# A change to a kernel

A Trainium2 kernel in raw Bass. Each change is traced through the code before it is run; then its result is given, and at the end why.

## The inputs

From the reference program:

~~~python
D_MODEL = 1024
BATCH = 1
SEQ = 512
DEPTH = 2
DEC_BATCH = 8
DEC_SEQ = 1
PAST_LEN = 1024
PAGE_SIZE = 128
HEAD_DIM = 64
D_MIX = D_MODEL
SB_HEADS = D_MIX // (4 * HEAD_DIM)
RET_HEADS = D_MIX // (4 * HEAD_DIM)
NSA_HEADS = D_MIX // (2 * HEAD_DIM)
NSA_KV = NSA_HEADS // 4
NSA_REP = NSA_HEADS // NSA_KV
D_SB = SB_HEADS * HEAD_DIM
D_RET = RET_HEADS * HEAD_DIM
D_NSA = NSA_HEADS * HEAD_DIM
D_NSA_KV = NSA_KV * HEAD_DIM
D_FF = 4 * D_MODEL
ROPE_THETA = 500000.0
ROT_DIM = HEAD_DIM // 4
RET_THETA = 10000.0
RET_CHUNK = 128
Q_BLOCK = 128
BLK_CMP = 32
BLK_SEL = 64
TOP_N = 16
WINDOW = 512
FORCE_SCORE = 1.0e4
NEG = -1.0e30
EPS = 1e-6
kernel_name = 'hymba_style_sb_retention_nsa_decoder_step'
~~~

The reference program's inputs, by name, type and shape:

~~~text
x_prompt: float32 [1, 512, 1024]
x_sample: float32 [8, 1, 1024]
cache_sb_k: float32 [2, 80, 128, 4, 64]
cache_sb_v: float32 [2, 80, 128, 4, 64]
cache_cmp_k: float32 [2, 80, 128, 2, 64]
cache_cmp_v: float32 [2, 80, 128, 2, 64]
cache_slc_k: float32 [2, 80, 128, 2, 64]
cache_slc_v: float32 [2, 80, 128, 2, 64]
state_win_k: float32 [2, 8, 512, 2, 64]
state_win_v: float32 [2, 8, 512, 2, 64]
state_ret: float32 [2, 8, 4, 64, 64]
page_table: int32 [8, 8]
norm1_g: float32 [2, 1024]
w_in: float32 [2, 1024, 3096]
nsa_q_norm: float32 [2, 64]
nsa_k_norm: float32 [2, 3, 64]
cmp_pos_k: float32 [2, 32, 64]
cmp_pos_v: float32 [2, 32, 64]
cmp_w_k: float32 [2, 64, 64]
cmp_w_v: float32 [2, 64, 64]
w_out: float32 [2, 1024, 1024]
norm2_g: float32 [2, 1024]
w_up: float32 [2, 1024, 4096]
w_down: float32 [2, 4096, 1024]
~~~

## The kernel

This version passes the check below. Parts that the changes do not touch are left out, as marked.

~~~python
import math
from contextlib import ExitStack
import numpy as np
import concourse.bass as bass
from concourse import mybir
F32 = mybir.dt.float32
BF16 = mybir.dt.bfloat16
I32 = mybir.dt.int32
ALU = mybir.AluOpType
ACT = mybir.ActivationFunctionType
AXX = mybir.AxisListType.X
P = 128
D = 1024
KD = D // P
SEQ, NB, DEPTH = 512, 8, 2
PAST, PAGE, NPAGE = 1024, 128, 8
HD = 64
TILES = SEQ // P + 1
# ... lines 19 to 23 left out
N_IN = 3096
SB_Q, SB_K, SB_V = 0, 256, 512
R_Q, R_K, R_V, R_G = 768, 1024, 1280, 1536
N_Q, C_K, C_V, S_K, S_V, W_K, W_V, N_G = 1792, 2304, 2432, 2560, 2688, 2816, 2944, 3072
# ... lines 28 to 31 left out
IT_WIN, IT_KW, IT_K, IT_VW, IT_V, IT_MIX, N_ITEMS = 0, 6, 7, 15, 16, 24, 42
# ... lines 33 to 37 left out
CONST_COLS = [("ident", 128), ("neg_ones", 128), ("neg_suffix", 128), ("neg_later", 128), ("ret_mask", 128),
              ("cos_r", TILES * 32), ("sin_r", TILES * 32), ("cos_n", TILES * 8), ("sin_n", TILES * 8),
              ("decay", TILES * 8), ("gam_last", 4), ("gam_one", 2), ("blk_ind", 4), ("blk_ind32", 32), ("sub_row", 1), ("grp", 64),
# ... lines 41 to 47 left out
N_CONST = _at
N_KEEP = CONST_AT["sb_neg"][0]
# ... lines 50 to 56 stand in the diff
        s, w = CONST_AT[name]
        c[:, s:s + w] = np.asarray(a, np.float32).reshape(P, w)
# ... lines 59 to 85 left out
    put("sub_row", (i % 16)[:, None])
# ... lines 87 to 101 left out
def rows(t):
    return P if t < 4 else NB
def cols(t):
    return slice(t * P, t * P + rows(t))
class Decoder:
# ... lines 107 to 114 left out
        self.ring = sb("ring", [P, SLOTS, SLOT])
# ... lines 116 to 129 left out
        self.gates = sb("gates", [P, TILES, 24])
        self.pos8_k = sb("pos8_k", [P, 8, HD])
        self.pos8_v = sb("pos8_v", [P, 8, HD])
        self.mapped = self.pos8_k[:].rearrange("p i d -> p (i d)")
# ... lines 134 to 141 left out
        self.pages = sb("pages", [P, NB], I32)
        self.row_f = sb("row_f", [P, NB])
        self.row_0 = sb("row_0", [P, 1])
        self.row_i = sb("row_i", [P, NB], mybir.dt.uint32)
        self.ps = ctx.enter_context(nc.psum_tensor("ps", [P, 8, 512], F32))
        self.psf = self.ps[:].rearrange("p b n -> p (b n)")
        self.proj = self.big[:, 0:TILES * N_IN].rearrange("p (t n) -> p t n", n=N_IN)
# ... lines 149 to 151 left out
        self.ttf = self.tt[:].rearrange("p j t -> p (j t)")
# ... lines 153 to 159 left out
        self.small_ready = new("small_ready")
        self.gain_ready = new("norm1_gain_ready")
        self.tables_ready = new("tables_ready")
# ... lines 163 to 173 left out
    def sem(self, name):
        return self.free_sems.pop(0)
    def c(self, name):
        s, w = CONST_AT[name]
        return self.cst[:, s:s + w]
# ... lines 179 to 192 left out
    def slot(self, i):
        return self.ring[:, i % SLOTS, :]
    def issue_until(self, sp, l, last):
        while self.issued < min(last, N_ITEMS):
# ... lines 197 to 203 left out
            dst, a = self.slot(i), self.ins
# ... lines 205 to 226 left out
    def load_w_in(self, sp, i, lay, ready):
        c = CHUNKS[i]
        src = self.ins["w_in"][lay, :, c * 512:(c + 1) * 512].rearrange("o (k p) n -> p (o k) n", p=P)
        sp.dma_start(self.slot(i).rearrange("p (k n) -> p k n", k=KD), src).then_inc(ready, 16)
# ... lines 231 to 234 left out
    def gather(self, pool, i):
# ... lines 236 to 239 left out
        for kind, (cache, off, w) in enumerate((("sb", 0, 256), ("slc", 2048, 128))):
            src = self.ins[f"cache_{cache}_{kv}"].rearrange("l n (s i) h d -> (l n s) (i h d)", s=16)
            pool.indirect_dma_start(out=self.slot(i)[:, off:off + 8 * w], out_offset=None, in_=src,
# ... lines 243 to 250 stand in the diff
        pool.indirect_dma_start(out=self.cmp_buffer(i), out_offset=None, in_=src,
                                in_offset=bass.IndirectOffsetOnAxis(ap=self.row_i[:, b:b + 1], axis=0)
                                ).then_inc(self.cmp_gathered[i % CMP_BUFS], 16)
    def program(self):
        nc = self.nc
        self.n_pool = self.ins["cache_sb_k"].shape[1]
# ... lines 257 to 270 left out
    def setup(self):
        nc, a = self.nc, self.ins
        first, x_ready = self.sem("first_consts"), [self.sem(f"x{t}_ready") for t in range(TILES)]
# ... lines 274 to 276 left out
        turned_of = lambda t, j: self.ps[:, 2 * (t % 2) + j, :].rearrange("p (k n) -> p k n", k=4)[:, :, 0:rows(t)]
        with nc.Block(no_gpsimd_drain=True) as block:
            @block.sync
            def _(sp):
                sp.dma_start(self.cst[:, 0:N_FIRST], self.consts[:, 0:N_FIRST]).then_inc(first, 16)
# ... lines 282 to 285 left out
                sp.dma_start(self.cst[:, N_FIRST:N_KEEP], self.consts[:, N_FIRST:N_KEEP]).then_inc(self.tables_ready, 16)
# ... lines 287 to 289 left out
            def _(act):
                self.load_gain(act, bass.ds(0, 1))
                act.preload_act_table_set("natural_log_exp_and_others")
                for t in range(TILES):
                    act.wait_ge(x_turned, t + 1)
                    act.activation(self.x_fm[:, 0:4, cols(t)], turned_of(t, 0), ACT.Copy).then_inc(low, 1)
# ... lines 296 to 300 left out
            def _(dve):
# ... lines 302 to 315 left out
            def _(pe):
                pe.wait_ge(first, 16)
# ... lines 318 to 334 left out
    def finish(self):
# ... lines 336 to 338 left out
        with nc.Block(no_gpsimd_drain=True) as block:
            @block.tensor
            def _(pe):
                for t in range(TILES):
# ... lines 343 to 345 left out
                    for k in range(KD):
                        ins = pe.transpose(self.ps[0:rows(t), 2 * (t % 2) + k // 4, (k % 4) * P:(k % 4 + 1) * P],
# ... lines 348 to 350 left out
            def _(act):
                for t in range(TILES):
                    act.wait_ge(turned, t + 1)
                    act.activation(y[0:rows(t), t, 0:512], self.ps[0:rows(t), 2 * (t % 2), :], ACT.Copy
                                   ).then_inc(low, 1)
            @block.vector
            def _(dve):
                for t in range(TILES):
                    dve.wait_ge(turned, t + 1)
                    dve.tensor_copy(y[0:rows(t), t, 512:1024], self.ps[0:rows(t), 2 * (t % 2) + 1, :]
                                    ).then_inc(high, 1)
            @block.sync
            def _(sp):
                for t in range(TILES):
# ... lines 365 to 367 left out
                    sp.dma_start(dst, y[0:rows(t), t, :]).then_inc(stored, 16)
# ... lines 369 to 371 left out
        def link(instr):
            n[0] += 1
            instr.then_inc(chain, 1)
            eng.wait_ge(chain, n[0])
# ... lines 376 to 390 left out
    def project(self):
        nc, l, pj = self.nc, self.l, self.proj
        plain_mm, plain_copied = self.sem("proj_plain_mm"), self.sem("proj_plain_copied")
        m_a, m_b, m_c, m_e, m_f, m_g = (self.sem("pm_" + n) for n in ("p1", "p2", "p6", "p7", "p4", "p3"))
        n_1, n_2, n_3 = self.sem("pm_snap1"), self.sem("pm_snap2"), self.sem("pm_snap3")
        s_ready, t_ready = self.sem("pm_sums"), self.sem("pm_x_sums")
        e11, e21, e12, e22 = (self.sem("pm_" + n) for n in ("c11", "c21", "c12", "c22"))
        back_done, out_ready = self.sem("proj_turned_back"), self.sem("proj_out")
        tail_mm, tail_read = self.sem("proj_tail_mm"), self.sem("proj_tail_copied")
        turned, t_copied = self.sem("qk_turned"), self.sem("qk_copied")
# ... lines 401 to 414 stand in the diff
        n1_v, n1_rt, n1_tmp = (self.scr[:, i * TOK:(i + 1) * TOK] for i in range(3))
        stage = self.scr[:, 2880:3200]
        NP = 12
        halves = (slice(0, H), slice(H, TOK))
        h0, h1 = halves
        lo, hi, LO, HI = (lambda k: 2 * k), (lambda k: 2 * k + 1), slice(0, 8, 2), slice(1, 8, 2)
        four = lambda x: x.rearrange("p (k n) -> p k n", k=4)
        x_sum = [four(self.ttf[:, 2080:3120]), four(self.ttf[:, 3120:4160]),
# ... lines 423 to 430 left out
        for c in range(6):
            self.freed[c] = ((m_f, 2 * c + 1), (s_ready, 4 * (2 * c + 1))) if c + SLOTS <= IT_KW else ()
        def weights(p):
            return self.slot(p // 2).rearrange("p (k j h n) -> p k j h n", k=KD, j=2, h=2)[:, :, p % 2]
# ... lines 435 to 437 left out
        rsv = rs.rearrange("p (t h) -> p t h", t=TILES)
# ... lines 439 to 445 stand in the diff
        tk = [self.scr[:, 2464 + 48 * i:2512 + 48 * i] for i in range(4)]
        def kview(t, n):
            return pj[0:n, t, C_K:N_G].rearrange("p (c x) -> p c x", c=3)[:, :, 0:P].rearrange(
                "p c (g d) -> p c g d", g=2)
        with nc.Block(no_gpsimd_drain=True) as block:
            @block.sync
            def _(sp):
# ... lines 453 to 457 left out
                sp.wait_ge(self.small_ready, self.n_small)
            @block.tensor
            def _(pe):
                ident = self.c("ident")
                n_turns = 0
                def turn_qk():
                    nonlocal n_turns
                    t, second = divmod(n_turns, 2)
                    n = rows(t)
                    pe.wait_ge(c_map_copied, 2)
# ... lines 468 to 477 left out
                def turn_ret(t):
                    n = rows(t)
# ... lines 480 to 486 left out
                def turn_back(u):
# ... lines 488 to 500 left out
                    for t in range(4 if only_sample(u) else 0, TILES):
# ... lines 502 to 509 stand in the diff
                        if i == NB:
                            pe.wait_ge(c_pool_copied, 1)
                        at = P + 32 * (i % NB)
                        pe.matmul(self.ps[:, 7, at:at + 32], c_sum[i % 8], self.c("blk_ind32"), start=True, stop=True,
                                  skip_group_check=True).then_inc(c_pooled, 1)
# ... lines 515 to 526 left out
                def p4_p3(p):
# ... lines 528 to 532 left out
                    ins.then_inc(m_f, 1)
                    pe.wait_ge(e22, p)
                    pe.wait_ge(s_ready, 4 * p)
# ... lines 536 to 549 left out
                for p in range(1, NP):
# ... lines 551 to 558 left out
                    if p in QK_TURNS:
                        turn_qk()
                    p2(p)
                    if p in QK_TURNS:
                        turn_qk()
                    if p == TAIL_AT + 1:
                        pe.wait_ge(tail_read, 1)
                        pe.transpose(self.ps[:, 7, 384:512], tail_fm, ident).then_inc(tail_mm, 1)
                    if p == MAP_AT:
                        pe.wait_ge(c_pool_copied, 2)
                        pe.matmul(self.ps[:, 7, P:3 * P], self.phi_k[:], c_pl[:, 0:256], start=True, stop=True,
                                  skip_group_check=True).then_inc(c_mapped, 1)
                    if p >= 2:
# ... lines 572 to 579 stand in the diff
                        pe.wait_ge(t_ready, 4)
                    for k in range(4):
# ... lines 582 to 590 left out
                    if p in QK_TURNS:
# ... lines 592 to 595 left out
                                        skip_group_check=True)
                    ins.then_inc(m_e, 1)
# ... lines 598 to 605 stand in the diff
                            ins = pe.matmul(self.ps[:, 7, P + half * P:2 * P + half * P],
                                            c_pl[:, 256 + half * P:256 + (half + 1) * P], self.phi_v[:], start=True, stop=True,
                                            skip_group_check=True)
                        ins.then_inc(c_mapped, 1)
                    if p == TAIL_AT:
                        pe.wait_ge(self.small_ready, self.n_small)
# ... lines 612 to 629 left out
            def _(act):
                n_turns = 0
                def copy_qk():
                    nonlocal n_turns
                    t, second = divmod(n_turns, 2)
                    n = rows(t)
                    act.wait_ge(turned, n_turns + 1)
                    src = self.ps[:, 7, P:4 * P].rearrange("p (j n) -> p j n", j=3)[:, :, 0:n]
                    if second:
                        act.activation(self.tt[:, T_NQ + 3, cols(t)], src[:, 0, :], ACT.Copy, scale=HD ** -0.5)
                        act.activation(self.tt[:, T_SK:T_SK + 2, cols(t)], src[:, 1:3, :], ACT.Copy).then_inc(t_copied, 1)
                    else:
                        act.activation(self.tt[:, T_NQ:T_NQ + 3, cols(t)], src, ACT.Copy, scale=HD ** -0.5
                                       ).then_inc(t_copied, 1)
                    n_turns += 1
                def copy_ret(t):
                    n = rows(t)
                    act.wait_ge(turned, 2 * TILES + t + 1)
                    src = self.ps[:, 2 * (t % 2), :].rearrange("p (j n) -> p j n", j=4)[:, :, 0:n]
                    act.activation(self.tt[:, T_RQ:T_RQ + 4, cols(t)], src, ACT.Copy).then_inc(t_copied, 1)
# ... lines 650 to 655 stand in the diff
                        if (c == 3 and f >= 2) or (c == 4 and f < 2):
                            r0 = 2 * (f % 2)
                            dst = pj[0:n, tiles, N_Q + r0 * P:N_Q + (r0 + 2) * P].rearrange(
                                "p t (r g d) -> p t r g d", r=2, g=2)[:, :, :, g, :]
                            src = src.rearrange("p t (r d) -> p t r d", r=2)
                        else:
                            c0 = {3: R_G, 4: C_K - 2 * P}.get(c, c * 512) + f * P
                            dst = pj[0:n, tiles, c0:c0 + P]
                        ins = act.activation(dst, src, ACT.Copy)
                    ins.then_inc(out_ready, 1)
                def snap(p, summed, u, h, done):
                    act.wait_ge(summed, p)
                    act.activation(fm(u)[:, h], bank(p, 0), ACT.Copy, scale=q_scale(p)).then_inc(done, 1)
                def head_squares(t):
                    n = rows(t)
                    if t >= 2:
                        act.wait_ge(sq_summed, t - 1)
# ... lines 673 to 685 stand in the diff
                    act.activation(n1_rt[:, hx], n1_v[:, hx], ACT.Ln).then_inc(n1_root, 1)
                    act.wait_ge(n1_root, 2 * x + 1)
                    act.activation(n1_rt[:, hx], n1_rt[:, hx], ACT.Exp, scale=-0.5).then_inc(n1_root, 1)
                for x in range(2):
                    act.wait_ge(plain_mm, x + 1)
                    act.activation(fm(x).rearrange("p (x n) -> p x n", x=2), self.ps[:, 2 * x:2 * x + 2, 0:H], ACT.Copy
                                   ).then_inc(plain_copied, 1)
                for p in range(1, NP + 1):
# ... lines 694 to 697 left out
                    if p == NORM_AT:
                        act.wait_ge(var_ready, 1)
                        act.activation(rs, ms, ACT.Ln).then_inc(root, 1)
                        act.wait_ge(root, 1)
                        act.activation(rs, rs, ACT.Exp, scale=-0.5).then_inc(root, 1)
                    if p in QK_TURNS:
                        copy_qk()
                        copy_qk()
                    if p == MAP_AT:
                        act.wait_ge(c_mapped, 1)
                        act.activation(self.mapped[:, 0:256], self.ps[:, 7, P:3 * P], ACT.Copy).then_inc(c_map_copied, 1)
                    if p >= 2:
                        act.wait_ge(m_f, p - 1)
                        act.activation(fm(2 * p - 1)[:, h0], bank(p - 1, 0), ACT.Copy, scale=q_scale(p - 1)).then_inc(e21, 1)
                    if p in QK_TURNS:
                        copy_qk()
                    if p == TAIL_AT + 1:
                        act.wait_ge(tail_mm, 2)
                        act.activation(pj[:, 0:4, N_G:N_IN],
                                       self.ps[:, 7, 384:512].rearrange("p (t n) -> p t n", t=4)[:, :, 0:24], ACT.Copy
                                       ).then_inc(tail_read, 1)
                        act.wait_ge(tail_read, 2)
                    if p == SQUARES_AT:
# ... lines 721 to 729 stand in the diff
                        copy_ret(0)
                        copy_ret(1)
                    take_back(2 * p - 2)
                    if p in QK_TURNS:
                        copy_qk()
                    if p == SQUARES_AT:
                        head_squares(2)
                    if p < NP:
# ... lines 738 to 746 stand in the diff
                    if p == TAIL_AT:
                        act.wait_ge(tail_mm, 1)
# ... lines 749 to 764 stand in the diff
            def _(dve):
                link = self.linker(dve, "proj_dve_chain")
# ... lines 767 to 776 left out
                for x in range(2):
# ... lines 778 to 783 left out
                    dve.wait_ge(n1_r, x + 1)
                    for k in range(KD):
# ... lines 786 to 801 stand in the diff
                    dve.tensor_tensor(w_sum[0], w[:, LO, 1, :], w[:, HI, 1, :], ALU.add).then_inc(s_ready, 1)
                    dve.tensor_tensor(w_sum[2], w[:, LO, 0, :], w[:, LO, 1, :], ALU.subtract).then_inc(s_ready, 1)
                    dve.wait_ge(s_ready, 4 * p - 3)
                    dve.tensor_tensor(w_sum[1], w_sum[0], w[:, LO, 0, :], ALU.subtract).then_inc(s_ready, 1)
                def sum_4(p):
                    if p >= 2:
                        dve.wait_ge(m_g, p - 1)
                    dve.wait_ge(s_ready, 4 * p - 1)
                    dve.tensor_tensor(w_sum[3], weights(p)[:, HI, 0, :], w_sum[1], ALU.subtract).then_inc(s_ready, 1)
                def combine(p, u, h, x, done):
                    out, scale = fm(u)[:, h], q_scale(p)
                    if scale == 1.0:
                        dve.tensor_tensor(out, out, bank(p, x), ALU.add).then_inc(done, 1)
# ... lines 815 to 822 stand in the diff
                        dve.tensor_reduce(c_sum[i % 8], self.cmp_buffer(i).rearrange("p (i n) -> p n i", i=8), AXX, ALU.add
                                          ).then_inc(c_summed, 1)
                def head_sums():
                    for t in range(TILES):
                        n = rows(t)
                        dve.wait_ge(sq_made, t + 1)
                        dve.tensor_reduce(msv[0:n, t, 0:8], sq_q[t % 2][0:n], AXX, ALU.add)
                        dve.tensor_reduce(msv[0:n, t, 8:14], sq_k[t % 2][0:n], AXX, ALU.add).then_inc(sq_summed, 1)
                    dve.wait_ge(sq_summed, TILES)
# ... lines 832 to 837 left out
                def queries(t):
                    n = rows(t)
                    q = pj[0:n, t, N_Q:N_Q + 512].rearrange("p (h d) -> p h d", d=HD)
                    link(dve.tensor_tensor(q, q, rsv[0:n, t, 0:8].unsqueeze(2).broadcast_to([n, 8, HD]), ALU.mult))
                    link(dve.tensor_tensor(q, q, self.gq[0:n].unsqueeze(1).broadcast_to([n, 8, HD]), ALU.mult))
                    self.rope(dve, link, q, 8, cosn[0:n, t, :].unsqueeze(1).broadcast_to([n, 8, 8]),
# ... lines 844 to 856 stand in the diff
                    x = pj[0:n, t, R_Q:R_V].rearrange("p (h d) -> p h d", d=HD)
                    self.rope(dve, link, x, 32, cosr[0:n, t, :].unsqueeze(1).broadcast_to([n, 8, 32]),
                              sinr[0:n, t, :].unsqueeze(1).broadcast_to([n, 8, 32]),
                              [q[0:n].rearrange("p (h d) -> p h d", h=8) for q in t_ret], [n, 8])
                    dve.tensor_copy(self.spare[0:n, 1152 + t:1153 + t], self.c("sub_row")[0:n]).then_inc(roped, 1)
# ... lines 862 to 865 left out
                dve.tensor_tensor(x_sum[1], x[:, HI, h1], x_sum[0], ALU.subtract).then_inc(t_ready, 1)
                sums_123(1)
# ... lines 868 to 873 stand in the diff
                        dve.wait_ge(n_1, p)
                        combine(p, 2 * p, h0, 1, e11)
# ... lines 876 to 880 left out
                    if p == 1:
                        dve.tensor_copy(self.ident_b[:], self.c("ident"))
# ... lines 883 to 915 stand in the diff
                dec = self.c("decay").rearrange("p (t x) -> p t x", t=TILES)
                cosn = self.c("cos_n").rearrange("p (t x) -> p t x", t=TILES)
                sinn = self.c("sin_n").rearrange("p (t x) -> p t x", t=TILES)
                pool.wait_ge(rows_ready, 1)
                for i in range(CMP_BUFS):
                    self.gather_cmp(pool, i)
                pool.wait_ge(self.small_ready, self.n_small)
                for i in range(C_ITEMS):
                    pool.wait_ge(self.cmp_gathered[i % CMP_BUFS], 16 * (i // CMP_BUFS + 1))
# ... lines 925 to 928 left out
                    if i >= 1 and i - 1 + CMP_BUFS < C_ITEMS:
                        pool.wait_ge(c_summed, i)
                        self.gather_cmp(pool, i - 1 + CMP_BUFS)
                pool.wait_ge(rs_ready, 1)
                pool.wait_ge(self.tables_ready, 16)
                for t in range(TILES):
                    n = rows(t)
# ... lines 936 to 945 left out
                for t in range(TILES):
                    n = rows(t)
                    pool.wait_ge(roped, t + 1)
# ... lines 949 to 959 stand in the diff
                 (stage, self.consts[:, N_KEEP:N_CONST]),
# ... lines 961 to 963 left out
        loads += [(self.pages[16 * j:16 * (j + 1), :],
# ... lines 965 to 975 left out
        with self.nc.allow_non_contiguous_dma("small gains"):
            for dst, src in loads:
                sp.dma_start(dst, src).then_inc(self.small_ready, 16)
        self.n_small = 16 * len(loads)
# ... lines 980 to 983 left out
    def store_heads(self, sp):
        o, l, pj = self.outs, self.l, self.proj
# ... lines 986 to 995 left out
    def stick_breaking_and_retention(self):
        nc, pj, o, a = self.nc, self.proj, self.outs, self.ins
        lay = bass.ds(self.l, 1)
        kv_mm, kv_read, st_ready = (self.sem(s) for s in ("ret_kv_mm", "ret_kv_summed", "ret_state"))
        s_ready, masked, pv_done, o_taken = (self.sem(s) for s in ("ret_inner", "ret_masked", "ret_pv", "ret_out_read"))
# ... lines 1001 to 1007 left out
        weighted, pooled, p_copied, mapped = (self.sem(s) for s in ("cp_weighted", "cp_pooled", "cp_copied",
# ... lines 1009 to 1011 left out
        slot = self.slot(IT_K + 1)
# ... lines 1013 to 1037 left out
        with nc.Block(no_gpsimd_drain=True) as block:
            @block.tensor
            def _(pe):
# ... lines 1041 to 1059 left out
                def ret_scores(h):
# ... lines 1061 to 1066 left out
                    ins.then_inc(s_ready, 1)
# ... lines 1068 to 1121 left out
                pe.matmul(self.ps[0:16, 6, P:2 * P], pl[:, 16:32], self.phi_v[:], start=True, stop=True,
                          skip_group_check=True).then_inc(mapped, 1)
# ... lines 1124 to 1157 left out
            def _(act):
                def softplus(h):
# ... lines 1160 to 1163 left out
                    act.activation(e, e, ACT.Exp, scale=-1.0).then_inc(e_ready, 1)
                    act.wait_ge(e_ready, h + 1)
                    act.activation(e, e, ACT.Ln, bias=1.0).then_inc(ln_ready, 1)
                def weights(h):
                    l = lbuf[h % 2]
                    act.wait_ge(log_ready, h + 1)
                    act.activation(l, l, ACT.Exp).then_inc(w_ready, 1)
                def copy_turned(h):
                    act.wait_ge(w_turned, h + 1)
                    act.activation(ebuf[h % 2], sb_z[h % 2], ACT.Copy).then_inc(wt_copied, 1)
                def take_sb_output(x):
                    act.wait_ge(sb_done, 2 * x + 2)
                    act.activation(pj[:, 2 * x:2 * x + 2, SB_Q:SB_Q + 256],
                                   self.ps[:, 6, :].rearrange("p (a n) -> p a n", a=2), ACT.Copy).then_inc(sb_o_read, 1)
# ... lines 1178 to 1191 left out
                act.activation(r, var, ACT.Ln).then_inc(root, 1)
                act.wait_ge(root, 1)
                act.activation(r, r, ACT.Exp, scale=-0.5).then_inc(root, 1)
                act.wait_ge(s_var_ready, 1)
                act.activation(s_r, s_var, ACT.Ln).then_inc(s_root, 1)
                act.wait_ge(s_root, 1)
                act.activation(s_r, s_r, ACT.Exp, scale=-0.5).then_inc(s_root, 1)
                take_sb_output(1)
            @block.vector
            def _(dve):
# ... lines 1202 to 1217 left out
                def mask_inner(h):
                    dve.wait_ge(s_ready, h + 1)
# ... lines 1220 to 1251 left out
                dve.wait_ge(mapped, 1)
# ... lines 1253 to 1313 left out
            def _(sp):
# ... lines 1315 to 1317 left out
                sp.dma_start(s_g, self.gates[0:NB, 4, :]).then_inc(v_stored, 16)
# ... lines 1319 to 1350 left out
            def _(pool):
# ... lines 1352 to 1369 left out
    def sparse_attention(self):
        nc, l = self.nc, self.l
        prompt, sample = self.prompt_sparse(), self.sample_cached()
        def in_turn(eng, name):
            a, b = prompt[name](eng), sample[name](eng)
            step, live = 0, [a, b]
# ... lines 1376 to 1381 left out
        with nc.Block(no_gpsimd_drain=True) as block:
            @block.sync
            def _(sp):
# ... lines 1385 to 1390 left out
            def _(pe):
                in_turn(pe, "pe")
            @block.scalar
            def _(act):
                in_turn(act, "act")
            @block.vector
            def _(dve):
                in_turn(dve, "dve")
            @block.gpsimd
            def _(pool):
                for _ in sample["pool"](pool):
                    pass
    def prompt_sparse(self):
        pj = self.proj
# ... lines 1405 to 1426 left out
        slot = lambda u, g: (2 * u + g) % 4
# ... lines 1428 to 1451 left out
        def turn(pe, w, g):
            qt, br, _ = pairs[w]
# ... lines 1454 to 1498 left out
        def act_steps(act):
            def exp(u, g):
# ... lines 1501 to 1509 left out
                if br == 0:
                    act.activation(pr[:, 0:P], pr[:, 0:P], ACT.Exp).then_inc(exp_done, 2)
                else:
                    act.activation(pr[:, 0:nk], bank(u, g)[:, 0:nk], ACT.Exp, bias=nmax[slot(u, g)],
                                   accum_out=rsum[:, slot(u, g):slot(u, g) + 1]).then_inc(exp_done, 1)
            def scale(w, g):
# ... lines 1516 to 1521 left out
                act.activation(pr, pr, ACT.Copy, scale=rcp[:, k:k + 1]).then_inc(normed, 1)
            def copy(w, g):
# ... lines 1524 to 1530 left out
                if br == 0:
                    act.activation(ptc[n % 2], turn_bank(0)[:, 0:P], ACT.Copy).then_inc(copied, 2)
# ... lines 1533 to 1604 left out
    def sample_cached(self):
        pj, ident = self.proj, self.c("ident")
        sem = self.sem
# ... lines 1608 to 1674 left out
        def pe_steps(pe):
# ... lines 1676 to 1760 left out
            for step in range(2 * NB):
# ... lines 1762 to 1764 left out
                last = step == 2 * NB - 1
# ... lines 1766 to 1785 left out
        def copy_keys(eng, u):
# ... lines 1787 to 1791 left out
            else:
                eng.activation(kt[1], self.ps[:, 7, :], ACT.Copy).then_inc(copied[1], 1)
# ... lines 1794 to 1911 left out
        def act_steps(act):
# ... lines 1913 to 1921 left out
            act.activation(esb, esb, ACT.Exp, scale=-1.0).then_inc(e_r, 1)
            yield
            act.wait_ge(e_r, 1)
            act.activation(esb, esb, ACT.Ln, bias=1.0).then_inc(ln_r, 1)
            act.wait_ge(cmax, 1)
            act.activation(pcmp, pcmp, ACT.Exp, bias=sm(1), accum_out=sm(5)).then_inc(cexp, 1)
            yield
            act.wait_ge(w_max, 1)
            act.activation(pwin, pwin, ACT.Exp, bias=sm(3), accum_out=sm(11)).then_inc(w_exp, 1)
            yield
            act.wait_ge(s_max, 1)
            act.activation(pslc, pslc, ACT.Exp, bias=sm(9), accum_out=sm(14)).then_inc(s_exp, 1)
# ... lines 1934 to 1936 left out
            act.activation(sb_fill, z.rearrange("p (i b h) -> p b i h", i=8, b=NB), ACT.Exp).then_inc(w_r, 1)
# ... lines 1938 to 1974 left out
    def mix_and_mlp(self):
        nc, l, pj = self.nc, self.l, self.proj
        sem = self.sem
        turned, t_copied, s_placed = sem("op_turned"), sem("op_copied"), sem("op_sample_placed")
        m_a, m_b, m_c, m_e, m_f, m_g = (sem("mx_" + n) for n in ("p1", "p2", "p6", "p7", "p4", "p3"))
        n_1, n_2, n_3 = sem("mx_snap1"), sem("mx_snap2"), sem("mx_snap3")
        s_ready, e11, e21, e12, e22 = (sem("mx_" + n) for n in ("sums", "c11", "c21", "c12", "c22"))
# ... lines 1982 to 1992 left out
        for item in range(IT_MIX, N_ITEMS):
            last = 2 * (item - IT_MIX) + 2
# ... lines 1995 to 2015 left out
        def moving(u):
            kind, q, _ = units[u]
# ... lines 2018 to 2024 left out
        with nc.Block(no_gpsimd_drain=True) as block:
            @block.sync
            def _(sp):
# ... lines 2028 to 2043 left out
            def _(pe):
# ... lines 2045 to 2083 left out
                def p4_p3(u):
# ... lines 2085 to 2089 left out
                    ins.then_inc(m_f, 1)
                    pe.wait_ge(e22, u + 1)
                    pe.wait_ge(s_ready, 4 * u + 4)
# ... lines 2093 to 2096 left out
                for u in range(N + 1):
# ... lines 2098 to 2111 left out
                    if u < N:
# ... lines 2113 to 2118 left out
                        pe.wait_ge(s_ready, 4 * u + 3)
# ... lines 2120 to 2152 left out
            def _(pool):
# ... lines 2154 to 2200 left out
            def _(act):
                for x in range(2):
                    act.activation(self.xtv[:, x, 0:SEQ].rearrange("p (a n) -> p a n", a=2),
                                   pj[:, 2 * x:2 * x + 2, SB_Q:SB_Q + 256], ACT.Copy).then_inc(t_copied, 1)
                for t in range(4):
                    act.wait_ge(turned, t + 1)
                    act.activation(self.xtv[:, 2:4, cols(t)], self.ps[:, t, 0:256].rearrange("p (k n) -> p k n", k=2),
                                   ACT.Copy).then_inc(t_copied, 1)
# ... lines 2209 to 2212 left out
                def snap(u, j, summed, taken, done):
# ... lines 2214 to 2218 left out
                    act.activation(tmp(u, j), bank(u, 0), ACT.Copy).then_inc(done, 1)
                def square(u, j, f, h, made, n):
                    kind, q, i = units[u]
                    act.wait_ge(made, n)
                    act.activation(hid[q % 2][:, f, h], tmp(u, j), ACT.Square, scale=0.5).then_inc(hid_done, 1)
                for u in range(N + 1):
                    if u < N and u != 4:
                        snap(u, 0, m_a, p11, n_1)
                    if u == 5:
                        act.wait_ge(var_ready, 1)
                        act.activation(root_t, var, ACT.Ln).then_inc(root, 1)
                        act.wait_ge(root, 1)
                        act.activation(root_t, root_t, ACT.Exp, scale=-0.5).then_inc(root, 1)
                    if u < N and u != 4:
                        snap(u, 1, m_c, p12, n_2)
                    if u >= 1:
# ... lines 2235 to 2242 left out
                        if kind == "out":
# ... lines 2244 to 2249 left out
                            act.activation(xg[:, hi(i), :], self.x_fm[:, hi(i), :], ACT.Copy,
                                           scale=self.g2[:, hi(i):hi(i) + 1]).then_inc(gained, 1)
# ... lines 2252 to 2275 left out
            def _(dve):
                link = self.linker(dve, "mx_dve_chain")
                def weight_sums(u):
# ... lines 2279 to 2283 left out
                    dve.tensor_tensor(s[:, 0], w[:, LO, 1, :], w[:, HI, 1, :], ALU.add).then_inc(s_ready, 1)
                    dve.tensor_tensor(s[:, 2], w[:, LO, 0, :], w[:, LO, 1, :], ALU.subtract).then_inc(s_ready, 1)
                    dve.wait_ge(s_ready, 4 * u + 1)
                    dve.tensor_tensor(s[:, 1], s[:, 0], w[:, LO, 0, :], ALU.subtract).then_inc(s_ready, 1)
                    dve.wait_ge(s_ready, 4 * u + 3)
                    dve.tensor_tensor(s[:, 3], w[:, HI, 0, :], s[:, 1], ALU.subtract).then_inc(s_ready, 1)
# ... lines 2290 to 2306 left out
                for u in range(N + 1):
# ... lines 2308 to 2322 left out
                    if u >= 1:
                        w = u - 1
                        kind, q, i = units[w]
                        if kind == "up":
                            dve.wait_ge(e11, w + 1)
                            gated(w, 0, tmp(w, 0), r0)
                            dve.wait_ge(m_f, w + 1)
# ... lines 2330 to 2333 left out
                        else:
                            dve.wait_ge(m_f, w + 1)
# ... lines 2336 to 2396 left out
~~~

## The check

Each version is built for the chip and then run in the instruction-level simulator with its race detector on. The run must end, and the outputs must be finite and agree with the reference within bounds. A version can fail by a data race, a semaphore race, a deadlock, NaN or inf, wrong values, a read of memory that it has not written, or a refusal by the build. The simulator fills memory that was never written with NaN and refuses most reads of bytes that still belong to an earlier tile.

## Change 1, to the kernel above

~~~diff
--- before.py
+++ after.py
@@ -50,7 +50,7 @@
 N_FIRST = CONST_AT["neg_suffix"][0]
 SEMS_EVEN, SEMS_ODD = 80, 50
 VALUES_FROM = 34
-CMP_BUFS = 4
+CMP_BUFS = 3
 def shape_constants():
     c = np.zeros((P, N_CONST), np.float32)
     def put(name, a):
@@ -243,8 +243,8 @@
                                     in_offset=bass.IndirectOffsetOnAxis(ap=self.row_i[:, b:b + 1], axis=0)
                                     ).then_inc(self.gathered[i % SLOTS][kind], 16)
     def cmp_buffer(self, i):
-        x = i % CMP_BUFS
-        return self.proj[:, 4, 0:1024] if x == 3 else self.ttf[:, 4160 + 1024 * x:5184 + 1024 * x]
+        at = (4160, 5184, 6208)[i % CMP_BUFS]
+        return self.ttf[:, at:at + 1024]
     def gather_cmp(self, pool, i):
         kv, b = divmod(i, NB)
         src = self.ins[f"cache_cmp_{'kv'[kv]}"].rearrange("l n (s i) h d -> (l n s) (i h d)", s=16)
@@ -401,14 +401,16 @@
         ret_ready, q_ready, k_ready = self.sem("ret_roped"), self.sem("nsa_q_ready"), self.sem("nsa_k_ready")
         exps, var_ready, root, rs_ready = (self.sem(s) for s in ("gate_exp", "head_var", "head_root", "head_rstd"))
         sq_made, sq_summed = self.sem("head_squares"), self.sem("head_sums")
-        gate_made, roped = self.sem("ret_gate_made"), self.sem("ret_turned")
+        gate_log, gate_made, roped = self.sem("gate_log"), self.sem("gate_made"), self.sem("ret_turned")
         n1_var, n1_root, n1_r, xn_ready = self.sem("n1_var"), self.sem("n1_root"), self.sem("n1_r"), self.sem("n1_x")
         gain_halved = self.sem("n1_gain")
         rows_ready, c_weighted, c_summed, c_pooled, c_pool_copied, c_mapped, c_map_copied = (
             self.sem(s) for s in ("gather_rows", "cmp_weighted", "cmp_summed", "cmp_pooled", "cmp_pool_copied",
                                   "cmp_mapped", "cmp_map_copied"))
-        C_ITEMS, SUM_FROM, POOL_FROM, MAP_AT = 2 * NB, 3, 4, 8
-        TAIL_AT, SQUARES_AT, NORM_AT, GATES_AT, QK_TURNS = 2, 7, 8, 10, (10, 11)
+        C_ITEMS, MAP_AT = 2 * NB, 9
+        sums_at = {3: (0, 3), 4: (3, 6), 5: (6, 9), 6: (9, 12), 7: (12, 16)}
+        pool_at = {4: (0, 2, 3), 5: (3, 5, 6), 6: (6, 8, 9), 7: (9, 11, 12), 8: (12, 14, 16)}
+        TAIL_AT, SQUARES_AT, NORM_AT, GATES_AT, QK_TURNS = 2, 8, 9, 10, (10, 11)
         c_sum = [self.spare[:, P * x:P * (x + 1)] for x in range(8)]
         c_pl = pj[:, 4, 1024:1536]
         H = TOK // 2
@@ -439,7 +441,7 @@
         tmp70 = self.scr[:, 2656:2726]
         sq_q = [pj[:, 2 * x, 1024:1536].rearrange("p (h d) -> p h d", d=HD) for x in range(2)]
         sq_k = [pj[:, 2 * x + 1, 1024:1408].rearrange("p (h d) -> p h d", d=HD) for x in range(2)]
-        e_rg = [self.slot(4)[:, 256 * t:256 * (t + 1)] for t in range(TILES)]
+        e_rg = self.slot(4)[:, 0:256 * TILES].rearrange("p (t n) -> p t n", t=TILES)
         tq = [self.scr[:, 2080 + 64 * i:2144 + 64 * i] for i in range(4)]
         t_ret = [self.spare[:, 256 * i:256 * (i + 1)] for i in range(4)]
         tail_fm = self.scr[:, 2336:2336 + P]
@@ -502,8 +504,8 @@
                         dst = self.ps[:, 3, t * P:(t + 1) * P] if t < 4 else sample_bank(u)
                         ins = pe.transpose(dst, fm(u)[:, cols(t)], ident)
                     ins.then_inc(back_done, 1)
-                def pool_keys(n, step):
-                    for i in range(4 * n + 2 * step, 4 * n + 2 * step + 2):
+                def pool_keys(first, last):
+                    for i in range(first, last):
                         pe.wait_ge(c_summed, i + 1)
                         if i == 0:
                             pe.wait_ge(tail_read, 2)
@@ -572,8 +574,8 @@
                         p4_p3(p - 1)
                     if p in QK_TURNS:
                         turn_qk()
-                    if POOL_FROM <= p < POOL_FROM + 4:
-                        pool_keys(p - POOL_FROM, 0)
+                    if p in pool_at:
+                        pool_keys(*pool_at[p][0:2])
                     pe.wait_ge(n_1, p)
                     pe.wait_ge(s_ready, 4 * p - 1)
                     if p == 1:
@@ -598,8 +600,8 @@
                     turn_back(2 * p - 1)
                     if p in QK_TURNS:
                         turn_qk()
-                    if POOL_FROM <= p < POOL_FROM + 4:
-                        pool_keys(p - POOL_FROM, 1)
+                    if p in pool_at:
+                        pool_keys(*pool_at[p][1:3])
                     if p == MAP_AT:
                         pe.wait_ge(c_map_copied, 1)
                         for half in range(2):
@@ -650,6 +652,8 @@
                 def take_back(u):
                     c, f = place(u)
                     act.wait_ge(back_done, u + 1)
+                    if u == 16:
+                        act.wait_ge(sq_summed, TILES)
                     for n, tiles, src in ((P, slice(0, 4), self.ps[:, 3, :]), (NB, slice(4, 5), sample_bank(u)))[only_sample(u):]:
                         src = src.rearrange("p (t n) -> p t n", n=P)
                         g = {3: 0, 4: 1}.get(c)
@@ -673,13 +677,25 @@
                     act.activation(sq_q[t % 2][0:n], pj[0:n, t, N_Q:N_Q + 512].rearrange("p (h d) -> p h d", d=HD), ACT.Square)
                     act.activation(sq_k[t % 2][0:n].rearrange("p (c g) d -> p c g d", c=3), kview(t, n), ACT.Square
                                    ).then_inc(sq_made, 1)
-                def gate_exps(t):
-                    n = rows(t)
-                    if t == 0:
-                        act.wait_ge(m_f, 9)
-                        act.wait_ge(s_ready, 36)
-                    act.activation(self.gates[0:n, t, :], pj[0:n, t, N_G:N_IN], ACT.Exp, scale=-1.0)
-                    act.activation(e_rg[t][0:n], pj[0:n, t, R_G:R_G + 256], ACT.Exp, scale=-1.0).then_inc(exps, 1)
+                def take_pooled(n):
+                    act.wait_ge(c_pooled, NB * (n + 1))
+                    act.activation(c_pl[:, 256 * n:256 * (n + 1)], self.ps[:, 7, P:3 * P], ACT.Copy
+                                   ).then_inc(c_pool_copied, 1)
+                gate_parts = ((self.gates[:, 0:4, :], pj[:, 0:4, N_G:N_IN]), (self.gates[0:NB, 4, :], pj[0:NB, 4, N_G:N_IN]),
+                              (e_rg[:, 0:4, :], pj[:, 0:4, R_G:R_G + 256]), (e_rg[0:NB, 4, :], pj[0:NB, 4, R_G:R_G + 256]))
+                def gate_exps():
+                    act.wait_ge(m_f, 9)
+                    act.wait_ge(s_ready, 36)
+                    for e, x in gate_parts:
+                        act.activation(e, x, ACT.Exp, scale=-1.0).then_inc(exps, 1)
+                def gate_logs():
+                    act.wait_ge(exps, 4)
+                    for e, _ in gate_parts:
+                        act.activation(e, e, ACT.Ln, bias=1.0).then_inc(gate_log, 1)
+                def gate_values():
+                    act.wait_ge(gate_log, 4)
+                    for e, _ in gate_parts:
+                        act.activation(e, e, ACT.Exp, scale=-1.0).then_inc(gate_made, 1)
                 for x in range(2):
                     hx = slice(x * H, (x + 1) * H)
                     act.wait_ge(n1_var, x + 1)
@@ -721,9 +737,8 @@
                         act.wait_ge(out_ready, 12)
                         head_squares(0)
                         head_squares(1)
-                    if p == MAP_AT + 1:
-                        act.wait_ge(c_mapped, 2)
-                        act.activation(self.mapped[:, 256:512], self.ps[:, 7, P:3 * P], ACT.Copy).then_inc(c_map_copied, 1)
+                    if p == 6:
+                        take_pooled(0)
                     if p < NP:
                         snap(p, m_c, 2 * p, h1, n_2)
                     if p == NP:
@@ -738,9 +753,6 @@
                         snap(p, m_e, 2 * p + 1, h1, n_3)
                     if p == SQUARES_AT:
                         head_squares(3)
-                    if p == GATES_AT:
-                        gate_exps(0)
-                        gate_exps(1)
                     take_back(2 * p - 1)
                     if p in QK_TURNS:
                         copy_qk()
@@ -749,16 +761,18 @@
                         act.activation(tail_fm, self.ps[:, 7, P:2 * P], ACT.Copy)
                         act.activation(pj[0:NB, 4, N_G:N_IN], self.ps[0:NB, 7, 2 * P:2 * P + 24], ACT.Copy
                                        ).then_inc(tail_read, 1)
-                    if p in (POOL_FROM + 1, POOL_FROM + 3):
-                        n = (p - POOL_FROM) // 2
-                        act.wait_ge(c_pooled, NB * (n + 1))
-                        act.activation(c_pl[:, 256 * n:256 * (n + 1)], self.ps[:, 7, P:3 * P], ACT.Copy
-                                       ).then_inc(c_pool_copied, 1)
+                    if p == 8:
+                        take_pooled(1)
+                    if p == MAP_AT:
+                        act.wait_ge(c_mapped, 2)
+                        act.activation(self.mapped[:, 256:512], self.ps[:, 7, P:3 * P], ACT.Copy).then_inc(c_map_copied, 1)
                     if p == SQUARES_AT:
                         head_squares(4)
                     if p == GATES_AT:
-                        for t in range(2, TILES):
-                            gate_exps(t)
+                        gate_exps()
+                    if p == GATES_AT + 1:
+                        gate_logs()
+                        gate_values()
                 for t in range(2, TILES):
                     copy_ret(t)
             @block.vector
@@ -786,16 +800,9 @@
                         dve.scalar_tensor_tensor(out=self.xtv[:, k, hx], in0=self.x_fm[:, k, hx],
                                                  scalar=self.g1[:, k:k + 1], in1=n1_rt[:, hx], op0=ALU.mult, op1=ALU.mult
                                                  ).then_inc(xn_ready, 1)
-                dve.wait_ge(self.tables_ready, 16)
-                dve.wait_ge(self.small_ready, self.n_small)
-                link(dve.tensor_copy(self.row_f[:], self.pages[:]))
-                link(dve.tensor_scalar(self.row_f[:], self.row_f[:], 16.0, self.c("sub_row"), ALU.mult, ALU.add))
-                link(dve.tensor_scalar(self.row_f[:], self.row_f[:], self.row_0[:], None, ALU.add))
-                dve.tensor_copy(self.row_i[:], self.row_f[:]).then_inc(rows_ready, 1)
-                link(dve.tensor_scalar(self.row_0[:], self.row_0[:], float(16 * self.n_pool), None, ALU.add))
                 def sums_123(p):
                     w = weights(p)
-                    if p % 2 == 0:
+                    if p == 1 or p % 2 == 0:
                         self.wait_item(dve, p // 2)
                     if p >= 2:
                         dve.wait_ge(m_e, p - 1)
@@ -815,8 +822,8 @@
                     else:
                         dve.scalar_tensor_tensor(out=out, in0=bank(p, x), scalar=scale, in1=out, op0=ALU.mult, op1=ALU.add
                                                  ).then_inc(done, 1)
-                def sum_items(n):
-                    for i in range(4 * n, 4 * n + 4):
+                def sum_items(first, last):
+                    for i in range(first, last):
                         dve.wait_ge(c_weighted, i + 1)
                         if i >= 8:
                             dve.wait_ge(c_pooled, i - 7)
@@ -844,13 +851,6 @@
                               sinn[0:n, t, :].unsqueeze(1).broadcast_to([n, 8, 8]),
                               [z[0:n].rearrange("p (h d) -> p h d", h=8) for z in tq], [n, 8])
                     dve.tensor_copy(tq[0][0:n, 0:1], tq[1][0:n, 0:1]).then_inc(q_ready, 1)
-                def make_gates(t):
-                    n = rows(t)
-                    dve.wait_ge(exps, t + 1)
-                    dve.tensor_scalar(self.gates[0:n, t, :], self.gates[0:n, t, :], 1.0, None, ALU.add)
-                    link(dve.tensor_scalar(e_rg[t][0:n], e_rg[t][0:n], 1.0, None, ALU.add))
-                    dve.reciprocal(self.gates[0:n, t, :], self.gates[0:n, t, :])
-                    dve.reciprocal(e_rg[t][0:n], e_rg[t][0:n]).then_inc(gate_made, 1)
                 def ret_rope(t):
                     n = rows(t)
                     dve.wait_ge(out_ready, 18)
@@ -868,6 +868,13 @@
                 dve.tensor_tensor(x_sum[2], x[:, HI, h1], x[:, LO, h1], ALU.subtract).then_inc(t_ready, 1)
                 dve.wait_ge(t_ready, 2)
                 dve.tensor_tensor(x_sum[3], x[:, HI, h0], x_sum[1], ALU.subtract).then_inc(t_ready, 1)
+                dve.wait_ge(self.tables_ready, 16)
+                dve.wait_ge(self.small_ready, self.n_small)
+                link(dve.tensor_copy(self.row_f[:], self.pages[:]))
+                link(dve.tensor_scalar(self.row_f[:], self.row_f[:], 16.0, self.c("sub_row"), ALU.mult, ALU.add))
+                link(dve.tensor_scalar(self.row_f[:], self.row_f[:], self.row_0[:], None, ALU.add))
+                dve.tensor_copy(self.row_i[:], self.row_f[:]).then_inc(rows_ready, 1)
+                link(dve.tensor_scalar(self.row_0[:], self.row_0[:], float(16 * self.n_pool), None, ALU.add))
                 for p in range(1, NP + 1):
                     if p < NP:
                         dve.wait_ge(m_b, p)
@@ -883,33 +890,28 @@
                         dve.tensor_copy(self.sb_neg_b[:], stage[:, 0:128])
                         dve.tensor_copy(self.nsa_neg_b[:], stage[:, 128:256])
                         dve.tensor_copy(self.cmp_neg_b[:], stage[:, 256:320])
-                    if SUM_FROM <= p < SUM_FROM + 4:
-                        sum_items(p - SUM_FROM)
+                    if p in sums_at:
+                        sum_items(*sums_at[p])
                     if p == SQUARES_AT:
                         head_sums()
                     if p == NORM_AT:
                         head_roots()
-                        queries(0)
-                        queries(1)
-                    if p == 9:
-                        for t in range(2, TILES):
+                        for t in range(3):
                             queries(t)
                     if p == 10:
-                        for t in range(3):
+                        for t in range(3, TILES):
+                            queries(t)
+                        for t in range(2):
                             ret_rope(t)
                     if p == 11:
-                        for t in range(3, TILES):
+                        for t in range(2, TILES):
                             ret_rope(t)
-                        make_gates(0)
-                        make_gates(1)
                     if p < NP:
                         dve.wait_ge(m_e, p)
                         dve.wait_ge(n_3, p)
                         combine(p, 2 * p + 1, h1, 2, e22)
                     if p + 1 < NP:
                         sums_123(p + 1)
-                for t in range(2, TILES):
-                    make_gates(t)
             @block.gpsimd
             def _(pool):
                 link = self.linker(pool, "proj_pool_chain")
@@ -949,11 +951,10 @@
                     x = pj[0:n, t, R_Q:R_V].rearrange("p (h d) -> p h d", d=HD)
                     pool.tensor_tensor(x, x, dec[0:n, t, :].unsqueeze(2).broadcast_to([n, 8, HD]), ALU.mult
                                        ).then_inc(ret_ready, 1)
-                for t in range(TILES):
-                    n = rows(t)
-                    pool.wait_ge(gate_made, t + 1)
-                    x = pj[0:n, t, R_G:R_G + 256]
-                    pool.tensor_tensor(x, x, e_rg[t][0:n], ALU.mult)
+                for n, tiles, made in ((P, slice(0, 4), 3), (NB, slice(4, 5), 4)):
+                    pool.wait_ge(gate_made, made)
+                    x = pj[0:n, tiles, R_G:R_G + 256]
+                    pool.tensor_tensor(x, x, e_rg[0:n, tiles, :], ALU.mult)
     def small_loads(self, sp, stage):
         a, o, lay = self.ins, self.outs, bass.ds(self.l, 1)
         loads = [(self.w_tail[:, :, 0:24], a["w_in"][lay, :, N_G:N_IN].rearrange("o (k p) n -> p (o k) n", p=P)),
~~~

### Trace

1. Hunks in order.
   - `CMP_BUFS` goes from 4 to 3. `cmp_buffer` uses ttf at 4160, 5184 and 6208; the `proj[:, 4, 0:1024]` buffer goes.
   - Semaphore `gate_log` is added. `MAP_AT` is 9, `SQUARES_AT` 8, `NORM_AT` 9; `sums_at` and `pool_at` are new tables.
   - `e_rg` becomes one [P,5,256] view of slot 4.
   - PE: `pool_keys(first, last)`, called twice per p.
   - ACT: a wait on `sq_summed` at u 16; `take_pooled` at p 6 and 8; V map copy at the end of p 9; gates as Exp, Ln, Exp at p 10 and 11.
   - DVE: page-row block moved after the x sums; `wait_item` for p 1; `make_gates` removed; queries and ropes redistributed.
   - Pool: two gate multiplies on `gate_made` 3 and 4.

2. Gather ring. The three offsets equal the old x = 0, 1, 2. Pool issues items 0, 1, 2 first. At i=1 it waits `c_summed` 1 and gathers item 3 into buffer 0, which item 0 has left. At i=7 it waits 7 and gathers 9 into buffer 0, last used by item 6. At i=13 it waits 13 and gathers 15 into buffer 0, last used by item 12. The wait `16 * (i // CMP_BUFS + 1)` gives 16 for items 0 to 2, 32 for 3 to 5, and 96 for 15. Each buffer has one DMA in flight, so the full count means landed data, as the Trainium skill's DMA page requires.

3. Can the ring and the sums block each other? DVE takes 0-2 at p 3, 3-5 at p 4, 6-8 at p 5, 9-11 at p 6, 12-15 at p 7. Item 15 needs its gather, which needs 13 sums; DVE has finished item 12 by then, so it progresses. For i >= 8, `dve.wait_ge(c_pooled, i - 7)`: item 8 at p 5 needs one pooled (PE p 4); 9-11 at p 6 need 2-4 (PE reaches 5 in its first call at p 5 plus the second); 12-15 at p 7 need 5-8, and PE pools 6 and 7 in its first call at p 6. None of these PE calls needs the later DVE work.

4. `pool_at` slices: p 4 gives (0,2),(2,3); p 6 gives (6,8),(8,9); p 8 gives (12,14),(14,16). All sixteen occur once. Each PE call uses sums made by DVE one p earlier.

5. Bank 7 hand-over. Item 8 reuses columns 128-159 and waits `c_pool_copied` 1. That comes from `take_pooled(0)` on ACT at p 6, needing `c_pooled` 8. Items 6 and 7 are in PE's first call, before `pe.wait_ge(n_1, p)`; ACT's copy stands before its `m_c` snap, and item 8 stands after `turn_back(2 * p - 1)`. No cycle.

6. Could PE write bank 7 elsewhere during that ACT read? `sample_bank` is not printed. Formerly item 8's wait stood in the first call, so the copy was ordered earlier. Now ACT copies before the `n_2` snap, while PE goes from its pool call to the `m_c` part. In the unchanged code at p 10 and 11, PE's third `turn_qk` is just before the same pool place, and ACT's third `copy_qk`, also reading all partitions of bank 7, precedes the same `m_c` snap. PE's following work therefore already meets an ACT read with the same ordering. The printed lines give no collision, though the omitted lines hold the exact wait.

7. `take_pooled(1)` is at the end of ACT p 8, after PE's (14,16). PE at p 9 waits `c_pool_copied` 2 before the K map. K map raises `c_mapped` to 1, ACT copies, PE waits `c_map_copied` 1, does V, and ACT waits `c_mapped` 2 after `take_back(17)`. Then `turn_qk` at p 10 finds `c_map_copied` 2. This closes without a loop. `mapped` overlays `pos8_k`; by then all sixteen items are weighted and pooled.

8. `c_pl` lies in `pj[:, 4, 1024:1536]`, where the ret_k and ret_v outputs land. `ret_rope` needs `out_ready` 18, which fits units 16 and 17 filling columns 1024-1279 and 18 and 19 the rest; the `CHUNKS` line is not printed. Does ACT overwrite `c_pl` before PE reads it? Units 16 and 17 come at p 9 after ACT's wait for `c_mapped` 1, so the K half has been read. Units 18 and 19 come at p 10, after `c_mapped` 2. Both halves are protected.

9. The squares scratch shares those columns in tiles 0-3. `if u == 16: act.wait_ge(sq_summed, TILES)` covers it. DVE's `head_sums` runs at p 8 and needs `sq_made` 5, finished by ACT at the end of p 8. ACT's last steps there need PE's turn of unit 15 and pooling of items 14 and 15, whose sums were made at p 7. PE therefore does not need DVE beyond its p 8 position, and no ring of waits arises.

10. Moved row block. `tables_ready` and `small_ready` now stand after `sums_123(1)`. Does that call lose a wait on its weights? It gains one: `if p == 1 or p % 2 == 0: self.wait_item(dve, p // 2)` waits item 0. `row_i` is still written behind links before `rows_ready`, which Pool waits. The stage copies at p 1 follow the moved `small_ready` wait.

11. Queries: t 0-2 at DVE p 9, t 3-4 at p 10. Five PE turns at p 10 need at most t 2; those at p 11 need t 2-4. Ropes at p 10 wait `out_ready` 18, met by ACT at the end of p 9. Their `t_ret` scratch overlays `c_sum`, whose last PE read is at p 8, well before `c_mapped` and the following `m_b`/`m_e` waits. No stale read.

12. Gates. Slot 4 holds item 4, used by p 8 and 9; `m_f` 9 and `s_ready` 36 precede the first write. `gates[:, 0:4, :]` and `pj[:, 0:4, N_G:N_IN]` are [128,4,24]; `e_rg` parts are [128,4,256] and [8,1,256], 1280 columns inside a 4096-column weight slot. The bytes exist: gate tails came with `tail_read` 2 and r_g with `out_ready` 12. In-place Ln waits `exps` 4 and the last Exp waits `gate_log` 4, so the same-engine dependencies are fenced.

13. exp(-ln(1+exp(-x))) is the sigmoid, equal to the old reciprocal. `gate_made` counts in strict FIFO order on ACT: 3 is the prompt e_rg and 4 the sample. Pool multiplies SBUF operands only. Removed `make_gates` waits concerned only data that DVE no longer touches in this block.

14. Semaphores: the listed names with `gate_log` come to 47, plus two chains, 49, within even the 50 set. Omitted allocations cannot be counted.

15. No step left a fault on the printed lines. The riskiest new access is `take_pooled(0)` reading bank 7 in mid p 6; `pe.wait_ge(c_pool_copied, 1)` before item 8 closes its reuse. Next is `c_pl` under units 16-19, closed by the `c_mapped` waits. The forecast is a pass, with some risk in the unprinted waits around `turn_back`.

Verdict before the run: it passes the check (chance of passing: 80 in 100).

### Result

The version passed the check. It also gave the right result on a Trainium2 chip.

## Why change 1 passed

A near version failed with a data race:

~~~text
RaceCondition: Single-core race (core 0)
READ(ring) without proper synchronization with prior op WRITE(ring) that updates slot0_first_ready to 16, but this READ only waited on slot0_first_ready >= 0. The prior op is SDMA packets on HWDGE queue of SP (qSPDynamicHW) engines 0,1,2,3,4,5,6,7,8,9,10,11,12,13,14,15 (#6 on engine 0).
Prior Instruction I-58 :  SP DMACopy out=[dt.float32@ring_set:[[12288, 128], [512, 8], [1, 512]]] in=[dt.float32@in_w_in_set+1536:[[3096, 128], [396288, 8], [1, 512]]] queue=qSPDynamicHW mode=Copy oob_is_err=True cce_op=AluOpType.bypass single_packet=False ant_dge_precooked=True  update:S[slot0_first_ready]+=16
[cut]
~~~

From that version to this one:

~~~diff
--- before.py
+++ after.py
@@ -803,5 +803,5 @@
                 def sums_123(p):
                     w = weights(p)
-                    if p % 2 == 0:
+                    if p == 1 or p % 2 == 0:
                         self.wait_item(dve, p // 2)
                     if p >= 2:
~~~

The easy place to break is `sums_123(1)` on DVE, which reads slot 0 of `ring` through `weights(1)`.

In the kernel before the change, two waits on the same queue stood ahead of that read: `dve.wait_ge(self.tables_ready, 16)` and `dve.wait_ge(self.small_ready, self.n_small)`. They belonged to the page-row block, but likely ordered the slot load as well. The SP order of these loads is not printed.

The change moves that block below the x sums. With `if p % 2 == 0:`, the call for p 1 then waits on nothing that covers slot 0. The near version's message fits this: a `READ(ring)` that "only waited on slot0_first_ready >= 0", against `DMACopy` I-58, which raises `slot0_first_ready` by 16 and fills [128, 8, 512] of `ring`. The reading instruction is cut off, but the one line that differs adds a wait for item 0 only to `sums_123(1)`, which ties the read to that call.

The passing version writes `if p == 1 or p % 2 == 0:`, so `self.wait_item(dve, p // 2)` waits for item 0. The deciding rule is in the Trainium skill's DMA page: only the full 16 means that all data has landed. The message supplies the missing wait. A chip run of the near version: not run.

The trace in hindsight. The forecast was right. Step 10 decided it: it saw the moved block and quoted the new `wait_item` for item 0. It noted that `tables_ready` and `small_ready` now stand after `sums_123(1)`, but not that they had likely covered the load of slot 0, and step 15 ranked the `take_pooled(0)` read as riskiest instead.

Step 12 is false in "[8,1,256]": `e_rg[0:NB, 4, :]` uses an integer index, so that ACT operand is [8,256]. Only Pool's `slice(4, 5)` gives [8,1,256].

The other counts hold: 47 semaphores and two chains, gathers of items 3, 9 and 15, and all sixteen pooled items.

Steps 6, 8 and 14 rest partly on left-out lines (`sample_bank`, `CHUNKS`, other allocations). For this run the pass settles those doubts in the checker; on the chip only a right result is known.

To carry over. When a block with waits is moved later on an engine's queue, check every read it used to precede, including reads unrelated to the block. Each read of a DMA-filled slot needs something ahead of it on its queue that covers the full 16, as `wait_item` does here.
